# A change to a kernel

A Trainium2 kernel in raw Bass. Each change is traced through the code before it is run; then its result is given, and at the end why.

## The inputs

From the reference program:

~~~python
D_MODEL = 1024
BATCH = 1
SEQ = 1024
DEPTH = 2
CHUNK = 64
SSD_HEADS = 16
SSD_HEAD_DIM = 64
SSD_INNER = SSD_HEADS * SSD_HEAD_DIM
SSD_GROUPS = 2
SSD_STATE = 128
SSD_CONV = 4
SSD_CHUNK = CHUNK
SSD_CONV_DIM = SSD_INNER + 2 * SSD_GROUPS * SSD_STATE
SGU_BLOCK = 128
SGU_GROUPS = 8
SGU_WIDTH = 1024
SGU_GROUP_DIM = SGU_WIDTH // SGU_GROUPS
EVEN_IN = SSD_INNER + SSD_CONV_DIM + SSD_HEADS + 2 * SGU_WIDTH
EVEN_MIX = SSD_INNER + SGU_WIDTH
DIFF_HEADS = 8
DIFF_HEAD_DIM = 64
DIFF_V_DIM = 2 * DIFF_HEAD_DIM
DIFF_QK = DIFF_HEADS * 2 * DIFF_HEAD_DIM
Q_BLOCK = 128
D_FF = 4 * D_MODEL
DEEPNORM_ALPHA = (2 * DEPTH) ** 0.25
DEEPNORM_BETA = (8 * DEPTH) ** -0.25
N_EVEN = (DEPTH + 1) // 2
N_ODD = DEPTH // 2
LN_EPS = 1e-5
kernel_name = 'hybrid_ssd_sgu_diffattn_deepnorm'
~~~

The reference program's inputs, by name, type and shape:

~~~text
x: float32 [1, 1024, 1024]
even_w_in: float32 [1, 1024, 4624]
even_conv_w: float32 [1, 4, 1536]
even_conv_b: float32 [1, 1536]
even_dt_bias: float32 [1, 16]
even_a_log: float32 [1, 16]
even_d: float32 [1, 16]
even_ssd_norm_w: float32 [1, 1024]
even_sgu_ln_g: float32 [1, 1024]
even_sgu_ln_b: float32 [1, 1024]
even_sgu_w: float32 [1, 8, 128, 128]
even_sgu_b: float32 [1, 8, 128]
even_w_out: float32 [1, 2048, 1024]
odd_w_qkv: float32 [1, 1024, 3072]
odd_lambda_q1: float32 [1, 64]
odd_lambda_k1: float32 [1, 64]
odd_lambda_q2: float32 [1, 64]
odd_lambda_k2: float32 [1, 64]
odd_subln_w: float32 [1, 128]
odd_w_out: float32 [1, 1024, 1024]
ln_mix_g: float32 [2, 1024]
ln_mix_b: float32 [2, 1024]
ln_ffn_g: float32 [2, 1024]
ln_ffn_b: float32 [2, 1024]
mlp_w_up: float32 [2, 1024, 4096]
mlp_w_down: float32 [2, 4096, 1024]
~~~

## The kernel

This version passes the check below. Parts that the changes do not touch are left out, as marked.

~~~python
import math
from contextlib import ExitStack, contextmanager
import concourse.bass as bass
from concourse import mybir
F32 = mybir.dt.float32
F32R = mybir.dt.float32r
ALU = mybir.AluOpType
ACT = mybir.ActivationFunctionType
P = 128
D = 1024
SEQ = 1024
KT = D // P
TT = SEQ // P
HALF = 512
F_FF = 4 * D
HEADS = 16
HPT = 2
GROUPS = 2
TPG = KT // GROUPS
CONV = 4
CHUNK = 64
QK = D
SGU_G = 8
DIFF_H = 8
ALPHA = 4.0 ** 0.25
EPS = 1e-5
LAMBDA_INIT = 0.8 - 0.6 * math.exp(-0.3)
SCALE = 64 ** -0.5
NEG = -1e30
SHARED = 46400 // 4 + TT * D
COL_Z, COL_X = 0, D
COL_B = 2 * D
COL_C = COL_B + GROUPS * P
COL_DT = COL_C + GROUPS * P
COL_U = COL_DT + HEADS
COL_V = COL_U + D
N_DT, N_SSD = 0, 1
SSD_TILES = 2 + 2 * TPG
N_SGU = N_SSD + GROUPS * SSD_TILES
N_MLP0 = N_SGU + SGU_G
N_ATT = N_MLP0 + F_FF // P
N_MLP1 = N_ATT + 3 * DIFF_H
N_END = N_MLP1 + F_FF // P
Q_SSD = 0
Q_V = Q_SSD + KT
Q_SGU = Q_V + KT
Q_MLP0 = Q_SGU + SGU_G
Q_ATT = Q_MLP0 + F_FF // P
Q_MLP1 = Q_ATT + DIFF_H
Q_END = Q_MLP1 + F_FF // P
D_SSD = 0
D_SGU = D_SSD + KT // 2
D_MLP0 = D_SGU + SGU_G // 2
D_MLP1 = D_MLP0 + F_FF // P // 2
D_END = D_MLP1 + F_FF // P // 2
H_SGU = KT
H_MLP0 = H_SGU + SGU_G
H_MLP1 = H_MLP0 + F_FF // P
ROW_CW, ROW_CB, ROW_NW, ROW_SUB = 0, CONV * 12, CONV * 12 + 12, CONV * 12 + 20
ROWS = ROW_SUB + 1
SMALL = 11
DA, ACS, DT, DECAY, CHUNKDECAY = range(5)
ORDER = [7, 0, 6, 1, 5, 2, 4, 3]
BLOCKS = TT + 1
GROUP = ((0, 1, 6, 7), (2, 3, 4, 5))
UP_AT = {0: (0, 0), 1: (0, 1), 2: (1, 0), 3: (1, 1), 5: (2, 0), 7: (2, 1)}
UNITS = [(s, b) for gr in GROUP for s in gr for b in range(2)]
UNITS_AT = {0: (0, 0), 1: (0, 3), 2: (3, 6), 3: (6, 8), 4: (8, 10), 5: (10, 12), 6: (12, 14), 7: (14, 16)}
class Chain:
    def __init__(self, eng, sem):
        self.eng, self.sem, self.k, self.off = eng, sem, 0, 0
    def __call__(self, ins):
        ins.then_inc(self.sem, 1)
        self.k += 1
        self.eng.wait_ge(self.sem, self.off + self.k)
    @contextmanager
    def loop(self, times, steps):
        with self.eng.Fori(0, times) as i:
            off, k = self.off, self.k
            if steps:
                self.off = self.off + i * steps
            yield i
            assert self.k - k == steps, (self.k - k, steps)
            self.off, self.k = off, k + steps * times
class Index:
    def __init__(self, at, off=0, half=0):
        self.at, self.off, self.half = at, off, half
    def __add__(self, k):
        return Index(self.at + k, self.off, self.half)
    def count(self, k, per=1):
        return self.off * per + (self.at * per + k)
    @property
    def slot(self):
        return self.at % 2
    def filled(self):
        return self.half * 16 + 16 * (self.at // 2 + 1)
def build(nc, t, out):
    with ExitStack() as ctx:
        program(nc, ctx, t, out)
def program(nc, ctx, t, out):
    def sb(name, shape, dt=F32, at=None):
        return (at or ctx).enter_context(nc.sbuf_tensor(name, shape, dt))
    def sem(name):
        return ctx.enter_context(nc.semaphore(name))
    act_hi = sb("act_hi", [P, KT, SEQ], F32R)
    act_lo = sb("act_lo", [P, KT, SEQ], F32R)
# ... lines 107 to 112 left out
    wd_hi = sb("wd_hi", [P, 2, D], F32R)
    wd_lo = sb("wd_lo", [P, 2, D], F32R)
    ident = sb("ident", [P, P])
    ones = sb("ones", [P, P])
    feat = sb("feat", [P, ROWS])
    skip = sb("skip", [P, KT])
    stats = sb("stats", [P, 2, 2, 6])
    moments = sb("moments", [P, 2, 4])
    rms = sb("rms", [P, GROUPS, TT])
    lam = sb("lam", [P, 8])
    cols = sb("cols", [P, 8])
    spare = sb("spare", [P, 1])
    inv0 = sb("inv0", [P, 2, TT])
    ostat = sb("ostat", [P, 3, TT])
    def share(*tensors, at=None):
        at = at or ctx
        return [sb(name, shape, dt, at) for name, shape, dt in tensors]
    at = ExitStack()
    big, = share(("big", [P, TT, D], F32), at=at)
# ... lines 132 to 163 left out
    acc = sb("acc", [P, TT, D])
# ... lines 165 to 168 left out
    up_ps = [ctx.enter_context(nc.psum_tensor(f"up_ps{i}", [P, SEQ], F32)) for i in range(2)]
    dn_ps = [ctx.enter_context(nc.psum_tensor(f"dn_ps{i}", [P, SEQ], F32)) for i in range(2)]
# ... lines 171 to 173 left out
    acc_in = sem("acc_in")
# ... lines 175 to 183 left out
    dn_free = sem("dn_free")
    hid_rounded = sem("hid_rounded")
    hid_ready = sem("hid_ready")
    tr_done = sem("tr_done")
    tr_rounded = sem("tr_rounded")
    tr_split = sem("tr_split")
    acc_ready = sem("acc_ready")
    ln_in = sem("ln_in")
    ln_var = sem("ln_var")
    ln_std = sem("ln_std")
    ln_done = sem("ln_done")
    dve_step = sem("dve_step")
    act_step = sem("act_step")
    par_t = sem("par_t")
    feat_ready = sem("feat_ready")
# ... lines 199 to 233 left out
    v_evac = sem("v_evac")
# ... lines 235 to 253 left out
    du_free = sem("du_free")
# ... lines 255 to 272 left out
    def halves(x):
        return x.rearrange("p (b n) -> p b n", b=2)
    def eight(ps):
        return ps[:, :].rearrange("p (k n) -> p k n", k=KT)
    def mlp_load(eng, load, l, n0):
        with eng.Fori(0, F_FF // P // 2) as i:
            for u in range(2):
                load(Index(n0 + u, i * 2, i), t["mlp_w_up"][l], (i * 2 + u) * P)
    def mlp_strips(eng, strip, l, q0):
        with eng.Fori(0, F_FF // P // 2) as i:
            for u in range(2):
                strip(Index(q0 + u, i * 2, i), t["mlp_w_down"][l], i * 2 * P + u * P)
    def ln_load(eng, number, gname, bname, l):
        eng.wait_ge(ln_done, TT * number)
        eng.dma_start(gam[:, :], t[gname][l].partition_broadcast(P)).then_inc(ln_in, 16)
        eng.dma_start(bet[:, :], t[bname][l].partition_broadcast(P)).then_inc(ln_in, 16)
    def wait_piece(eng, p):
        if p % 4 == 3:
            eng.wait_ge(v_done, TT * (p // 4 + 1))
        else:
            eng.wait_ge(v_piece, p // 4 * 3 + p % 4 + 1)
    def ebuf(s):
        w = (s + 1) * P
        return slice(0, w) if s >= 4 else slice(BLOCKS * P - w, BLOCKS * P)
    def four(ps):
        return ps.rearrange("p (k n) -> p k n", k=4)
    def hid_group(hid, gr):
        pairs = hid[:, 0, :].rearrange("p (a n) -> p a n", n=2 * P)
        return pairs[:, 0:4:3, :] if gr == 0 else pairs[:, 1:3, :]
    def group_ps(ps, gr):
        return ps.rearrange("p (a n) -> p a n", n=2 * P)
    block = ctx.enter_context(nc.Block())
    @block.sync
    def _(sp_):
        def load(n, w, col):
            if n.at >= 2:
                sp_.wait_ge(wu_split, n.count(-1))
            sp_.dma_start(wu_raw[:, n.slot], w.rearrange("(k p) n -> p k n", p=P)[:, :, bass.ds(col, P)]
                          ).then_inc(wu_in[n.slot], 16)
        for i in range(4):
            sp_.dma_start(big[:, 2 * i:2 * i + 2, :], x_tok[:, 2 * i:2 * i + 2, :]).then_inc(x_in[i], 16)
        load(Index(N_DT), w_in, COL_DT)
        for g in range(GROUPS):
# ... lines 316 to 336 left out
        def strip(q, w, row):
            if q.at >= 2:
                pool.wait_ge(wd_split, q.count(-1))
            pool.dma_start(wd_raw[:, q.slot], w[bass.ds(row, P), :]).then_inc(wd_in[q.slot], 16)
# ... lines 341 to 351 left out
        for dst, src in small:
# ... lines 353 to 393 left out
        def att_strip(q, row):
            pool.wait_ge(wd_split, q.count(0))
            pool.dma_start(wd_raw[:, 0], w_out1[bass.ds(row, P), :]).then_inc(wd_in[q.slot], 16)
# ... lines 397 to 405 left out
    def _(pe):
        mm = nc.tensor.matmul
        def three(ps, hi, lo, mhi, mlo, start, stop):
            mm(ps, hi, mhi, start=start, stop=False)
            mm(ps, hi, mlo, start=False, stop=False)
            return mm(ps, lo, mhi, start=False, stop=stop)
        def up(n):
            pe.wait_ge(wu_split, n.count(1))
            for b in range(2):
                if n.at >= 2:
                    pe.wait_ge(up_free, n.count(b - 3, 2))
                for k in range(KT):
                    cut = slice(b * HALF, (b + 1) * HALF)
                    last = three(up_ps[n.slot][:, cut], wu_hi[:, n.slot, k, :], wu_lo[:, n.slot, k, :],
                                 act_hi[:, k, cut], act_lo[:, k, cut], k == 0, k == KT - 1)
                last.then_inc(up_done, 1)
        def down(d, width, q, h):
            pe.wait_ge(wd_split, q.count(width))
            for s in range(TT):
                if 8 * d.at + s >= 2:
                    pe.wait_ge(dn_free, d.count(s - 1, TT))
                for c in range(width):
                    if s == 0:
# ... lines 429 to 432 left out
                            cut = slice(b * HALF, (b + 1) * HALF)
                            last = mm(dn_ps[s % 2][:, cut], st[:, row, tok], mv[:, w, cut],
                                      start=(c == 0 and (st, mv) == (hid_hi, wd_hi)),
                                      stop=(c == width - 1 and st is hid_lo))
                last.then_inc(dn_done, 1)
        def transposes(src, number):
            for s in range(TT):
                if s >= 2:
                    pe.wait_ge(tr_split, TT * number + s - 1)
                if number == 0:
                    pe.wait_ge(x_in[s // 2], 16)
                else:
                    pe.wait_ge(ln_done, TT * number + s + 1)
                for k in range(KT):
                    last = nc.tensor.transpose(up_ps[s % 2][:, k * P:(k + 1) * P], src[:, s, k * P:(k + 1) * P],
                                               ident[:, :])
                last.then_inc(tr_done, 1)
            pe.wait_ge(tr_split, TT * (number + 1))
        pe.wait_ge(consts, 7)
        transposes(big, 0)
        pe.wait_ge(small_in, 16 * SMALL)
        nc.tensor.transpose(dn_ps[0][:, 0:ROWS], rows[:, :], ident[0:ROWS, 0:ROWS])
        pe.wait_ge(feat_ready, 1)
        nc.tensor.transpose(dn_ps[0][:, HALF:HALF + KT], d_rep[:, :], ident[0:KT, 0:KT]).then_inc(par_t, 1)
        up(Index(N_DT))
        pe.wait_ge(up_free, 2)
# ... lines 459 to 468 left out
        for g in range(GROUPS):
# ... lines 470 to 484 left out
            with pe.Fori(0, TPG) as j:
                J = Index(g * TPG, j)
                xn = Index(n + 2, j * 2, j)
                def running_sums(head, ps):
                    for c in range(TT):
                        last = mm(ps[:, c * P:(c + 1) * P], parj[:, c, DA, head:head + 1].broadcast_to([P, P]),
                                  upper[:, :], start=True, stop=True, skip_group_check=True)
                    last.then_inc(cum_done, 1)
# ... lines 493 to 573 left out
        def mlp(n0, q0, d0, h0):
            with pe.Fori(0, F_FF // P // 2) as i:
                for u in range(2):
                    up(Index(n0 + u, i * 2, i))
                down(Index(d0, i), 2, Index(q0, i * 2, i), Index(h0, i * 2))
# ... lines 579 to 583 left out
        def up_half(n, b):
            if b == 0:
                pe.wait_ge(wu_split, n.count(1))
            pe.wait_ge(up_free, n.count(b, 2))
            for k in range(KT):
                last = three(fill_ps, wu_hi[:, n.slot, k, :], wu_lo[:, n.slot, k, :],
                             act_hi[:, k, b * HALF:(b + 1) * HALF], act_lo[:, k, b * HALF:(b + 1) * HALF],
                             k == 0, k == KT - 1)
            last.then_inc(up_done, 1)
        def scores(parity, k):
            s = ORDER[k]
            width = (s + 1) * P
            (qh, ql), (kh, kl) = qs[parity], ks[parity]
            for m in range(2):
                d = slice(m * 64, (m + 1) * 64)
                for at in range(0, width, HALF):
                    cut = slice(at, min(at + HALF, width))
                    last = three(dn_ps[m][:, cut], qh[d, s * P:(s + 1) * P], ql[d, s * P:(s + 1) * P],
                                 kh[d, cut], kl[d, cut], True, True)
            last.then_inc(s_done, 1)
        def units(H, at, to):
            for x in range(at, to):
                s, b = UNITS[x]
                pe.wait_ge(du_free, H.count(x, 2 * TT)) if H.at or x else None
                for st, mv in ((hid_hi, wd_hi), (hid_hi, wd_lo), (hid_lo, wd_hi)):
                    last = mm(unit_ps, st[:, 0, s * P:(s + 1) * P], mv[:, 0, b * HALF:(b + 1) * HALF],
                              start=(mv is wd_hi and st is hid_hi), stop=(st is hid_lo))
                last.then_inc(du_done, 1)
        def sums_of_squares(H, gr):
            pe.wait_ge(osq_done, H.count(gr + 1, 2))
            for c in range(4):
                last = mm(unit_ps[:, c:c + 1], osq[:, c * P:(c + 1) * P], ones[:, 0:1], start=True, stop=True,
                          skip_group_check=True)
            last.then_inc(osum_done, 1)
        def head(H, parity, n, down, more):
            prev = H + -1
            for k in range(TT):
                s = ORDER[k]
                K = k
# ... lines 623 to 693 left out
        last_head = Index(DIFF_H - 1)
        pe.wait_ge(du_free, last_head.count(0, 2 * TT))
        sums_of_squares(last_head, 1)
        pe.wait_ge(os_dve, last_head.count(2, 2))
        pe.wait_ge(wd_split, Q_MLP1)
        units(last_head, 0, 2 * TT)
# ... lines 700 to 702 left out
    def _(act):
        fn = nc.scalar.activation
        def round_up_weights(n):
            act.wait_ge(wu_in[n.slot], n.filled())
            if n.at >= 2:
                act.wait_ge(up_done, n.count(-2, 2))
            fn(wu_hi[:, n.slot], wu_raw[:, n.slot], ACT.Copy).then_inc(wu_rounded, 1)
        def round_strip(q):
            act.wait_ge(wd_in[q.slot], q.filled())
            fn(wd_hi[:, q.slot], wd_raw[:, q.slot], ACT.Copy).then_inc(wd_rounded, 1)
        def round_act(number, s):
            act.wait_ge(tr_done, TT * number + s + 1)
            fn(act_hi[:, :, s * P:(s + 1) * P], eight(up_ps[s % 2]), ACT.Copy).then_inc(tr_rounded, 1)
        def deviation(number, s):
            act.wait_ge(ln_var, TT * number + s + 1)
            m = moments[:, s % 2, 2:3]
            fn(m, m, ACT.Sqrt).then_inc(ln_std, 1)
        round_up_weights(Index(N_DT))
        for s in range(TT):
            round_act(0, s)
        act.wait_ge(par_t, 1)
        act.wait_ge(lam_dve, 1)
        fn(lam[:, 0:2], lam[:, 0:2], ACT.Exp).then_inc(lam_act, 1)
        fn(feat[:, :], dn_ps[0][:, 0:ROWS], ACT.Copy)
        fn(skip[:, :], dn_ps[0][:, HALF:HALF + KT], ACT.Copy).then_inc(feat_done, 1)
        round_up_weights(Index(N_DT + 1))
        for b in range(2):
            act.wait_ge(up_done, b + 1)
            fn(dtT[:, b * HALF:(b + 1) * HALF], up_ps[0][0:HEADS, b * HALF:(b + 1) * HALF], ACT.Identity,
               bias=dtb[:, 0:1]).then_inc(up_free, 1)
        act.wait_ge(dt_tok, 1)
        fn(sp[:, 0, :], dn_ps[1][:, 0:P], ACT.Abs).then_inc(act_step, 1)
        act.wait_ge(act_step, 1)
        fn(sp[:, 1, :], sp[:, 0, :], ACT.Exp, scale=-1.0).then_inc(sp_act, 1)
        fn(a_row[:, :], a_row[:, :], ACT.Exp).then_inc(sp_act, 1)
        act.wait_ge(sp_dve, 1)
# ... lines 739 to 742 left out
        def conv_in(n, conv):
            for b in range(2):
                act.wait_ge(up_done, n.count(b + 1, 2))
                if b == 0 and conv.at >= 1:
                    act.wait_ge(conv_done, conv.count(0))
                fn(cin[:, CONV - 1 + b * HALF:CONV - 1 + (b + 1) * HALF], up_ps[n.slot][:, b * HALF:(b + 1) * HALF],
                   ACT.Copy).then_inc(up_free, 1)
        def silu_conv(conv, x):
            act.wait_ge(conv_done, conv.count(1))
            fn(x, x, ACT.Silu).then_inc(silu_done, 1)
        act.wait_ge(par_ready, 2)
        for g in range(GROUPS):
# ... lines 755 to 763 left out
            with act.Fori(0, TPG) as j:
                J = Index(g * TPG, j)
# ... lines 766 to 771 left out
                for head in range(HPT):
                    if head == 1:
                        for b in range(2):
                            act.wait_ge(up_done, (xn + 1).count(b + 1, 2))
                            fn(big[:, bass.ds(j + g * TPG, 1), b * HALF:(b + 1) * HALF],
                               up_ps[0][:, b * HALF:(b + 1) * HALF].unsqueeze(1), ACT.Silu).then_inc(up_free, 1)
                    act.wait_ge(cum_done, J.count(head + 1, HPT))
                    if head:
# ... lines 780 to 786 left out
        for j in range(KT):
            if j >= 2:
                act.wait_ge(ysq_used, j - 1)
            fn((mt, c_dec)[j % 2][:, :], big[:, j, :], ACT.Square).then_inc(ysq, 1)
        act.wait_ge(rms_var, 1)
        fn(rms[:, :, :], rms[:, :, :], ACT.Sqrt).then_inc(rms_std, 1)
        for c in range(2):
            round_strip(Index(Q_SSD + c))
        act.wait_ge(acc_in, 16)
        for s in range(TT):
            fn(acc[:, s, :], acc[:, s, :], ACT.Copy, scale=ALPHA).then_inc(acc_ready, 1)
        for m in range(KT // 2):
            if m:
                act.wait_ge(dn_done, TT * (D_SSD + m))
            for c in range(2):
                j = 2 * m + c
                if m:
                    round_strip(Index(Q_SSD + j))
                fn(hid_hi[:, c, :], big[:, j, :], ACT.Copy, scale=feat[:, ROW_NW + j:ROW_NW + j + 1]
                   ).then_inc(hid_rounded, 1)
        def v_out(b):
            for s in range(TT):
                act.wait_ge(v_done, b * TT + s + 1)
                ps = (up_ps, dn_ps)[s // 4][s % 4 // 2][:, (s % 2) * HALF:(s % 2 + 1) * HALF]
                fn(big[:, s, b * HALF:(b + 1) * HALF], ps, ACT.Gelu).then_inc(v_evac, 1)
        for p in range(KT):
            if p < 2:
                act.wait_ge(dn_done, TT * D_SGU)
            else:
                wait_piece(act, p - 2)
# ... lines 817 to 822 left out
        with act.Fori(0, SGU_G // 2) as i:
            for u in range(2):
                n = Index(N_SGU + u, i * 2, i)
                h = Index(KT + u, i * 2)
                round_up_weights(n + 1)
                act.wait_ge(dn_done, Index(D_SGU, i).count(0, TT))
                round_strip(Index(Q_SGU + u, i * 2, i))
                act.wait_ge(hid_ready, h.count(0))
# ... lines 831 to 834 left out
                act.wait_ge(uy_ready, Index(u, i * 2).count(1))
                fn(hid_hi[:, u, :], u_t[:, :], ACT.Copy).then_inc(hid_rounded, 1)
        def mlp(n0, q0, d0, h0, l):
            def turn(i, last):
                for u in range(2):
                    n = Index(n0 + u, i * 2, i)
                    h = Index(h0 + u, i * 2)
                    tile = Index(l * (F_FF // P) + u, i * 2)
                    if not (last and u):
                        round_up_weights(n + 1)
                    act.wait_ge(dn_done, Index(d0, i).count(0, TT))
                    round_strip(Index(q0 + u, i * 2, i))
                    act.wait_ge(hid_ready, h.count(0))
                    for b in range(2):
                        cut = slice(b * HALF, (b + 1) * HALF)
                        act.wait_ge(up_done, n.count(b + 1, 2))
                        fn(relu_h[:, b, :], up_ps[n.slot][:, cut], ACT.Relu).then_inc(up_free, 1)
                        act.wait_ge(up_free, n.count(b + 1, 2))
                        fn(hid_hi[:, u, cut], relu_h[:, b, :], ACT.Square).then_inc(sq_rounded, 1)
            turns = F_FF // P // 2
            with act.Fori(0, turns - l) as i:
                turn(i, False)
            if l:
                turn(turns - 1, True)
        def norm(number):
            deviation(number, 0)
            for s in range(TT):
                if s + 1 < TT:
                    deviation(number, s + 1)
                if number < 4:
                    round_act(number, s)
                    fn(acc[:, s, :], acc[:, s, :], ACT.Copy, scale=ALPHA).then_inc(acc_ready, 1)
        norm(1)
        mlp(N_MLP0, Q_MLP0, D_MLP0, H_MLP0, 0)
        norm(2)
        pt_ps, o_ps = up_ps[0][:, 0:HALF], up_ps[0][:, HALF:SEQ]
        fill_ps = up_ps[1][:, 0:HALF]
        def half_out(n, c, b, parity):
            if c < 2:
                act.wait_ge(up_done, (n + c).count(b + 1, 2))
                fn((qs, ks)[c][parity][0][:, b * HALF:(b + 1) * HALF], fill_ps, ACT.Copy).then_inc(qkv_rounded, 1)
        def weights(H, k, parity):
            act.wait_ge(negmax, H.count(k + 1, TT))
            for m in range(2):
                e = e01[:, m, ebuf(ORDER[k])]
                last = fn(e, e, ACT.Exp, bias=cols[:, 2 + m:3 + m], scale=SCALE, accum_out=cols[:, 4 + m:5 + m])
            last.then_inc(e_done, 1)
        def group_out(H, gr):
            act.wait_ge(o_done, H.count(gr + 1, 2))
            fn(osq, o_ps, ACT.Square).then_inc(osq_done, 1)
            fn(hid_group(hid_hi, gr), group_ps(o_ps, gr), ACT.Copy, scale=feat[:, ROW_SUB:ROW_SUB + 1]
               ).then_inc(hid_rounded_att, 1)
        def deviations(H):
            act.wait_ge(os_ready, H.count(1))
            fn(ostat[:, 1, :], ostat[:, 1, :], ACT.Sqrt).then_inc(os_std, 1)
# ... lines 890 to 919 left out
        def round_att_strip(H):
            q = Index(Q_ATT + H.at, H.off, H.half)
            act.wait_ge(wd_in[q.slot], q.filled())
            fn(wd_hi[:, 0], wd_raw[:, 0], ACT.Copy).then_inc(wd_rounded, 1)
# ... lines 924 to 933 left out
        last_head = Index(DIFF_H - 1)
        head(last_head, 1, Index(N_MLP1), True, False, True)
        group_out(last_head, 1)
        deviations(last_head)
        act.wait_ge(du_done, last_head.count(0, 2 * TT))
        round_att_strip(last_head)
        norm(3)
# ... lines 941 to 943 left out
    def _(dve):
        ts, tt, stt = nc.vector.tensor_scalar, nc.vector.tensor_tensor, nc.vector.scalar_tensor_tensor
        step = Chain(dve, dve_step)
        def split_up_weights(n):
            dve.wait_ge(wu_rounded, n.count(1))
            tt(wu_lo[:, n.slot], wu_raw[:, n.slot], wu_hi[:, n.slot], ALU.subtract).then_inc(wu_split, 1)
        def split_strip(q):
            dve.wait_ge(wd_rounded, q.count(1))
            tt(wd_lo[:, q.slot], wd_raw[:, q.slot], wd_hi[:, q.slot], ALU.subtract).then_inc(wd_split, 1)
        def split_act(number, s):
            dve.wait_ge(tr_rounded, TT * number + s + 1)
            cut = slice(s * P, (s + 1) * P)
            tt(act_lo[:, :, cut], eight(up_ps[s % 2]), act_hi[:, :, cut], ALU.subtract).then_inc(tr_split, 1)
        def add_down(d, scale=None):
            for s in range(TT):
                dve.wait_ge(dn_done, d.count(s + 1, TT))
                if d.at:
                    dve.wait_ge(dn_free, d.count(s - TT + 1, TT))
                if scale is None:
                    ins = tt(acc[:, s, :], dn_ps[s % 2][:, :], acc[:, s, :], ALU.add)
                else:
                    ins = stt(acc[:, s, :], dn_ps[s % 2][:, :], scale(s), acc[:, s, :], ALU.mult, ALU.add)
                ins.then_inc(dn_free, 1)
        def norm(number, src, gain, bias):
            def variance(s):
                m = moments[:, s % 2]
                for b in range(2):
                    last = nc.vector.bn_stats(stats[:, s % 2, b, :], src[:, s, b * HALF:(b + 1) * HALF])
                step(last)
                step(nc.vector.bn_aggr(m[:, 0:2], stats[:, s % 2].rearrange("p b c -> p (b c)")))
                ts(m[:, 2:3], m[:, 1:2], EPS, None, ALU.add).then_inc(ln_var, 1)
            if number:
                dve.wait_ge(*{1: (dn_free, TT * D_MLP0), 2: (dn_free, TT * D_MLP1), 3: (du_free, 2 * TT * DIFF_H),
                               4: (dn_free, TT * D_END)}[number])
            else:
                dve.wait_ge(v_evac, 2 * TT)
            variance(0)
            dve.wait_ge(ln_in, 32 * (number + 1))
            for s in range(TT):
                if s + 1 < TT:
                    variance(s + 1)
                m = moments[:, s % 2]
                dve.wait_ge(ln_std, TT * number + s + 1)
                step(nc.vector.reciprocal(m[:, 3:4], m[:, 2:3]))
                step(ts(src[:, s, :], src[:, s, :], m[:, 0:1], m[:, 3:4], ALU.subtract, ALU.mult))
                step(tt(src[:, s, :], src[:, s, :], gain[:, :], ALU.mult))
                tt(src[:, s, :], src[:, s, :], bias[:, :], ALU.add).then_inc(ln_done, 1)
                if s and 0 < number < 4:
                    split_act(number, s - 1)
            if 0 < number < 4:
                split_act(number, TT - 1)
        dve.wait_ge(small_in, 16 * SMALL)
        for i in range(2):
            last = nc.vector.tensor_tensor_reduce(lrow[:, 2 * i, :], lrow[:, 2 * i, :], lrow[:, 2 * i + 1, :], 1.0, 0.0,
                                                  ALU.mult, ALU.add, lam[:, i:i + 1])
# ... lines 999 to 1009 left out
        dve.wait_ge(sp_act, 1)
        ts(one_e, e, 1.0, None, ALU.add).then_inc(sp_dve, 1)
        dve.wait_ge(sp_dve, 1)
        step(ts(rest, one_e, -1.0, None, ALU.add))
# ... lines 1014 to 1021 left out
        def ch(x):
            return x.rearrange("p (c h) -> p c h", h=HEADS)
# ... lines 1024 to 1032 left out
        def feature_params(tile):
            step(nc.vector.tensor_copy(parf[:, 0:CONV + 1], feat[:, 0:ROW_NW].rearrange("p (k f) -> p k f", f=12)
                                       [:, :, bass.ds(tile, 1)].squeeze(2)))
        def conv(n, x):
            dve.wait_ge(up_free, n.count(2, 2))
            step(ts(x, cin[:, 0:SEQ], parf[:, 0:1], parf[:, CONV:CONV + 1], ALU.mult, ALU.add))
            for k in range(1, CONV):
                ins = stt(x, cin[:, k:k + SEQ], parf[:, k:k + 1], x, ALU.mult, ALU.add)
                step(ins) if k < CONV - 1 else ins.then_inc(conv_done, 1)
        dve.wait_ge(par_ready, 2)
        step(nc.vector.memset(cin[:, 0:CONV - 1], 0.0))
        for g in range(GROUPS):
# ... lines 1045 to 1054 left out
            with step.loop(TPG, 11) as j:
                J = Index(g * TPG, j)
# ... lines 1057 to 1065 left out
                for head in range(HPT):
# ... lines 1067 to 1074 left out
                    if head == 0:
# ... lines 1076 to 1083 left out
                        for c in range(2, TT):
                            for hh in range(HPT):
                                hs = slice(hh * 64, (hh + 1) * 64)
                                ins = stt(state[:, c, hs], state[:, c - 1, hs],
                                          parj[:, c - 1, CHUNKDECAY, hh:hh + 1],
                                          up_ps[1][:, (c - 1) * P + hh * 64:(c - 1) * P + (hh + 1) * 64],
                                          ALU.mult, ALU.add)
                            step(ins) if c < TT - 1 else ins.then_inc(scan_done, 1)
                    dve.wait_ge(mexp_done, J.count(head + 1, HPT))
                    tt(mt[:, :], mt[:, :], cb[:, :], ALU.mult)
                    dve.wait_ge(cexp_done, J.count(head + 1, HPT))
                    tt(c_dec[:, :], c_dec[:, :], cT[:, :], ALU.mult).then_inc(mc_ready, 1)
                dve.wait_ge(y_done, J.count(HPT, HPT))
                stt(xsT[:, :], xsT[:, :], parf[:, 5:6], up_ps[0][:, :], ALU.mult, ALU.add).then_inc(y_read, 1)
                dve.wait_ge(y_read, J.count(g + 2))
                dve.wait_ge(up_free, (xn + 1).count(2, 2))
                y = big[:, bass.ds(j + g * TPG, 1), :].squeeze(1)
                tt(y, y, xsT[:, :], ALU.mult).then_inc(yg_ready, 1)
        dve.wait_ge(ysq_used, KT)
        ts(rms[:, :, :].rearrange("p g s -> p (g s)"), dn_ps[0][:, 0:GROUPS * TT], 1.0 / (TPG * P), EPS,
           ALU.mult, ALU.add).then_inc(rms_var, 1)
        dve.wait_ge(rms_std, 1)
        nc.vector.reciprocal(rms[:, :, :], rms[:, :, :]).then_inc(rms_ready, 1)
        dve.wait_ge(rms_ready, 1)
        for m in range(KT // 2):
            for c in range(2):
# ... lines 1110 to 1112 left out
                stt(hid_lo[:, c, :], big[:, j, :], feat[:, ROW_NW + j:ROW_NW + j + 1], hid_hi[:, c, :],
                    ALU.mult, ALU.subtract).then_inc(hid_ready, 1)
            if m == 0:
                dve.wait_ge(acc_ready, TT)
            add_down(Index(D_SSD + m), lambda s: rms[:, m // 2, s:s + 1])
        for p in range(KT):
            split_strip(Index(Q_V + p))
        norm(0, big, vgam, vbet)
        step(nc.vector.memset(wsT[64:P, 0:64], 0.0))
        with dve.Fori(0, SGU_G // 2) as i:
            for u in range(2):
                n = Index(N_SGU + u, i * 2, i)
                g = Index(u, i * 2)
                split_up_weights(n + 1)
                split_strip(Index(Q_SGU + u, i * 2, i))
                dve.wait_ge(ws_t, g.count(1))
                nc.vector.tensor_copy(wsT[0:64, :], dn_ps[0][0:64, 0:P])
                nc.vector.tensor_copy(wsT[64:P, 64:P], dn_ps[0][64:P, 64:P]).then_inc(ws_ready, 1)
                dve.wait_ge(up_free, n.count(2, 2))
                dve.wait_ge(mix_done, g.count(1))
                tt(u_t[:, :], u_t[:, :], dn_ps[1][:, :], ALU.mult).then_inc(uy_ready, 1)
                dve.wait_ge(hid_rounded, Index(KT + u, i * 2).count(1))
                tt(hid_lo[:, u, :], u_t[:, :], hid_hi[:, u, :], ALU.subtract).then_inc(hid_ready, 1)
            add_down(Index(D_SGU, i))
        norm(1, acc, gam, bet)
        def mlp(n0, q0, d0, l):
            dve.wait_ge(acc_ready, TT * (1 + n0_round[n0]))
            def turn(i, last):
                for u in range(2):
                    n = Index(n0 + u, i * 2, i)
                    tile = Index(l * (F_FF // P) + u, i * 2)
                    if not (last and u):
                        split_up_weights(n + 1)
                    split_strip(Index(q0 + u, i * 2, i))
                    for b in range(2):
                        cut = slice(b * HALF, (b + 1) * HALF)
                        dve.wait_ge(up_free, n.count(b + 1, 2))
                        tt(sq_h[:, b, :], relu_h[:, b, :], relu_h[:, b, :], ALU.mult).then_inc(sq_done, 1)
                        dve.wait_ge(sq_done, tile.count(b + 1, 2))
                        dve.wait_ge(sq_rounded, tile.count(b + 1, 2))
                        ins = tt(hid_lo[:, u, cut], sq_h[:, b, :], hid_hi[:, u, cut], ALU.subtract)
                    ins.then_inc(hid_ready, 1)
                add_down(Index(d0, i))
            turns = F_FF // P // 2
            with dve.Fori(0, turns - l) as i:
                turn(i, False)
            if l:
                turn(turns - 1, True)
        n0_round = {N_MLP0: 1, N_MLP1: 3}
        mlp(N_MLP0, Q_MLP0, D_MLP0, 0)
        norm(2, acc, gam, bet)
        dve.wait_ge(tab_iota, 1)
        step(ts(e01[:, 0, 0:SEQ], tab[:, :], -0.5 / SCALE, None, ALU.mult))
        step(stt(tab[:, :], tab[:, :], 0.5 / SCALE, e01[:, 0, 0:SEQ], ALU.mult, ALU.min))
# ... lines 1167 to 1169 left out
        def half_out(n, H, c, b, parity):
            cut = slice(b * HALF, (b + 1) * HALF)
            if c < 2:
                hi, lo = (qs, ks)[c][parity]
                dve.wait_ge(qkv_rounded, H.count(2 * c + b + 1, 4))
                tt(lo[:, cut], fill_ps, hi[:, cut], ALU.subtract).then_inc(up_free, 1)
            else:
                dve.wait_ge(up_done, (n + c).count(b + 1, 2))
                nc.vector.tensor_copy(vT[:, cut], fill_ps).then_inc(up_free, 1)
        def biased(H, k):
            w = (ORDER[k] + 1) * P
            dve.wait_ge(s_done, H.count(k + 1, TT))
            nc.vector.memset(spare[:, :], 0.0)
            for m in range(2):
                last = nc.vector.tensor_tensor_reduce(e01[:, m, ebuf(ORDER[k])], dn_ps[m][:, 0:w], tab[:, SEQ - w:SEQ],
                                                      1.0, -3e38, ALU.add, ALU.max, cols[:, m:m + 1])
            last.then_inc(s_biased, 1)
            dve.wait_ge(s_biased, H.count(k + 1, TT))
            ts(cols[:, 2:4], cols[:, 0:2], -SCALE, None, ALU.mult).then_inc(negmax, 1)
        def combine(H, k, parity):
            s = ORDER[k]
            dve.wait_ge(e_done, H.count(k + 1, TT))
            nc.vector.reciprocal(inv0[:, parity, s:s + 1], cols[:, 4:5])
            step(nc.vector.reciprocal(cols[:, 6:7], cols[:, 5:6]))
            step(stt(cols[:, 7:8], cols[:, 4:5], lam[:, 3:4], cols[:, 6:7], ALU.mult, ALU.mult))
            stt(e01[:, 0, ebuf(s)], e01[:, 1, ebuf(s)], cols[:, 7:8], e01[:, 0, ebuf(s)], ALU.mult, ALU.add
                ).then_inc(attn_ready, 1)
        def group_lo(H, gr):
            dve.wait_ge(hid_rounded_att, H.count(gr + 1, 2))
            stt(hid_group(hid_lo, gr), group_ps(o_ps, gr), feat[:, ROW_SUB:ROW_SUB + 1], hid_group(hid_hi, gr),
                ALU.mult, ALU.subtract).then_inc(o_read, 1)
        def group_sums(H, gr, parity):
            at = 4 * gr
            dve.wait_ge(osum_done, H.count(gr + 1, 2))
            for lo in range(2):
                g2 = GROUP[gr][2 * lo]
                step(tt(ostat[:, 0, g2:g2 + 2], unit_ps[:, 2 * lo:2 * lo + 2], inv0[:, parity, g2:g2 + 2], ALU.mult))
                last = tt(ostat[:, 0, g2:g2 + 2], ostat[:, 0, g2:g2 + 2], inv0[:, parity, g2:g2 + 2], ALU.mult)
            last.then_inc(os_dve, 1)
        def factors(H, parity):
            dve.wait_ge(os_dve, H.count(2, 2))
            ts(ostat[:, 1, :], ostat[:, 0, :], 1.0 / P, EPS, ALU.mult, ALU.add).then_inc(os_ready, 1)
            dve.wait_ge(os_std, H.count(1))
            step(nc.vector.reciprocal(ostat[:, 1, :], ostat[:, 1, :]))
            step(stt(ostat[:, 2, :], ostat[:, 1, :], 1.0 - LAMBDA_INIT, inv0[:, parity, :], ALU.mult, ALU.mult))
        def units(H, at, to):
            for x in range(at, to):
                s, b = UNITS[x]
                cut = slice(b * HALF, (b + 1) * HALF)
                dve.wait_ge(du_done, H.count(x + 1, 2 * TT))
                if H.at:
                    dve.wait_ge(du_free, (H + -1).count(x + 1, 2 * TT))
                stt(acc[:, s, cut], unit_ps, ostat[:, 2, s:s + 1], acc[:, s, cut], ALU.mult, ALU.add
                    ).then_inc(du_free, 1)
        def split_att_strip(H):
            dve.wait_ge(wd_rounded, Index(Q_ATT + H.at, H.off).count(1))
            tt(wd_lo[:, 0], wd_raw[:, 0], wd_hi[:, 0], ALU.subtract).then_inc(wd_split, 1)
# ... lines 1227 to 1276 left out
        combine(Index(0), 0, 0)
        dve.wait_ge(acc_ready, 3 * TT)
        head(Index(0), 0, Index(N_ATT + 3), False, True, False)
        with step.loop(DIFF_H // 2 - 1, 46) as i:
            for u in range(2):
                head(Index(1 + u, i * 2), 1 - u, Index(N_ATT + 6 + 3 * u, i * 6, i * 3), True, True, True)
        last_head = Index(DIFF_H - 1)
        head(last_head, 1, Index(N_MLP1), True, False, True)
        group_lo(last_head, 1)
        group_sums(last_head, 1, 1)
        factors(last_head, 1)
        split_att_strip(last_head)
        units(last_head, 0, 2 * TT)
        norm(3, acc, gam, bet)
        mlp(N_MLP1, Q_MLP1, D_MLP1, 1)
        norm(4, acc, gam, bet)
_INS = ['x', 'even_w_in', 'even_conv_w', 'even_conv_b', 'even_dt_bias', 'even_a_log', 'even_d', 'even_ssd_norm_w',
        'even_sgu_ln_g', 'even_sgu_ln_b', 'even_sgu_w', 'even_sgu_b', 'even_w_out', 'odd_w_qkv', 'odd_lambda_q1',
        'odd_lambda_k1', 'odd_lambda_q2', 'odd_lambda_k2', 'odd_subln_w', 'odd_w_out', 'ln_mix_g', 'ln_mix_b',
        'ln_ffn_g', 'ln_ffn_b', 'mlp_w_up', 'mlp_w_down']
def kernel(**inputs):
# ... lines 1298 to 1302 left out
    for name in _INS:
        a = np.ascontiguousarray(inputs[name])
        arrays[f"in_{name}"] = a
        aps[name] = nc.dram_tensor(f"in_{name}", a.shape, mybir.dt.from_np(a.dtype), kind="ExternalInput").ap()
    out = nc.dram_tensor("out", arrays["in_x"].shape, F32, kind="ExternalOutput").ap()
# ... lines 1308 to 1311 left out
~~~

## The check

Each version is built for the chip and then run in the instruction-level simulator with its race detector on. The run must end, and the outputs must be finite and agree with the reference within bounds. A version can fail by a data race, a semaphore race, a deadlock, NaN or inf, wrong values, a read of memory that it has not written, or a refusal by the build. The simulator fills memory that was never written with NaN and refuses most reads of bytes that still belong to an earlier tile.

## Change 1, to the kernel above

~~~diff
--- before.py
+++ after.py
@@ -116,8 +116,8 @@
     ones = sb("ones", [P, P])
     feat = sb("feat", [P, ROWS])
     skip = sb("skip", [P, KT])
-    stats = sb("stats", [P, 2, 2, 6])
-    moments = sb("moments", [P, 2, 4])
+    stats = sb("stats", [P, TT, 2, 6])
+    moments = sb("moments", [P, TT, 4])
     rms = sb("rms", [P, GROUPS, TT])
     lam = sb("lam", [P, 8])
     cols = sb("cols", [P, 8])
@@ -189,6 +189,7 @@
     tr_split = sem("tr_split")
     acc_ready = sem("acc_ready")
     ln_in = sem("ln_in")
+    stats_done = sem("stats_done")
     ln_var = sem("ln_var")
     ln_std = sem("ln_std")
     ln_done = sem("ln_done")
@@ -286,6 +287,8 @@
         eng.wait_ge(ln_done, TT * number)
         eng.dma_start(gam[:, :], t[gname][l].partition_broadcast(P)).then_inc(ln_in, 16)
         eng.dma_start(bet[:, :], t[bname][l].partition_broadcast(P)).then_inc(ln_in, 16)
+    def ln_order(number):
+        return [s for gr in GROUP for s in gr] if number == 3 else list(range(TT))
     def wait_piece(eng, p):
         if p % 4 == 3:
             eng.wait_ge(v_done, TT * (p // 4 + 1))
@@ -436,15 +439,15 @@
                                       stop=(c == width - 1 and st is hid_lo))
                 last.then_inc(dn_done, 1)
         def transposes(src, number):
-            for s in range(TT):
-                if s >= 2:
-                    pe.wait_ge(tr_split, TT * number + s - 1)
+            for x, s in enumerate(ln_order(number)):
+                if x >= 2:
+                    pe.wait_ge(tr_split, TT * number + x - 1)
                 if number == 0:
                     pe.wait_ge(x_in[s // 2], 16)
                 else:
-                    pe.wait_ge(ln_done, TT * number + s + 1)
+                    pe.wait_ge(ln_done, TT * number + x + 1)
                 for k in range(KT):
-                    last = nc.tensor.transpose(up_ps[s % 2][:, k * P:(k + 1) * P], src[:, s, k * P:(k + 1) * P],
+                    last = nc.tensor.transpose(up_ps[x % 2][:, k * P:(k + 1) * P], src[:, s, k * P:(k + 1) * P],
                                                ident[:, :])
                 last.then_inc(tr_done, 1)
             pe.wait_ge(tr_split, TT * (number + 1))
@@ -710,12 +713,13 @@
         def round_strip(q):
             act.wait_ge(wd_in[q.slot], q.filled())
             fn(wd_hi[:, q.slot], wd_raw[:, q.slot], ACT.Copy).then_inc(wd_rounded, 1)
-        def round_act(number, s):
-            act.wait_ge(tr_done, TT * number + s + 1)
-            fn(act_hi[:, :, s * P:(s + 1) * P], eight(up_ps[s % 2]), ACT.Copy).then_inc(tr_rounded, 1)
-        def deviation(number, s):
-            act.wait_ge(ln_var, TT * number + s + 1)
-            m = moments[:, s % 2, 2:3]
+        def round_act(number, x):
+            act.wait_ge(tr_done, TT * number + x + 1)
+            s = ln_order(number)[x]
+            fn(act_hi[:, :, s * P:(s + 1) * P], eight(up_ps[x % 2]), ACT.Copy).then_inc(tr_rounded, 1)
+        def deviation(number, x):
+            act.wait_ge(ln_var, TT * number + x + 1)
+            m = moments[:, ln_order(number)[x], 2:3]
             fn(m, m, ACT.Sqrt).then_inc(ln_std, 1)
         round_up_weights(Index(N_DT))
         for s in range(TT):
@@ -792,9 +796,6 @@
         fn(rms[:, :, :], rms[:, :, :], ACT.Sqrt).then_inc(rms_std, 1)
         for c in range(2):
             round_strip(Index(Q_SSD + c))
-        act.wait_ge(acc_in, 16)
-        for s in range(TT):
-            fn(acc[:, s, :], acc[:, s, :], ACT.Copy, scale=ALPHA).then_inc(acc_ready, 1)
         for m in range(KT // 2):
             if m:
                 act.wait_ge(dn_done, TT * (D_SSD + m))
@@ -804,6 +805,10 @@
                     round_strip(Index(Q_SSD + j))
                 fn(hid_hi[:, c, :], big[:, j, :], ACT.Copy, scale=feat[:, ROW_NW + j:ROW_NW + j + 1]
                    ).then_inc(hid_rounded, 1)
+            if m == 0:
+                act.wait_ge(acc_in, 16)
+                for s in range(TT):
+                    fn(acc[:, s, :], acc[:, s, :], ACT.Copy, scale=ALPHA).then_inc(acc_ready, 1)
         def v_out(b):
             for s in range(TT):
                 act.wait_ge(v_done, b * TT + s + 1)
@@ -857,12 +862,11 @@
             if l:
                 turn(turns - 1, True)
         def norm(number):
-            deviation(number, 0)
-            for s in range(TT):
-                if s + 1 < TT:
-                    deviation(number, s + 1)
-                if number < 4:
-                    round_act(number, s)
+            for x in range(TT):
+                deviation(number, x)
+            if number < 4:
+                for x, s in enumerate(ln_order(number)):
+                    round_act(number, x)
                     fn(acc[:, s, :], acc[:, s, :], ACT.Copy, scale=ALPHA).then_inc(acc_ready, 1)
         norm(1)
         mlp(N_MLP0, Q_MLP0, D_MLP0, H_MLP0, 0)
@@ -950,11 +954,22 @@
         def split_strip(q):
             dve.wait_ge(wd_rounded, q.count(1))
             tt(wd_lo[:, q.slot], wd_raw[:, q.slot], wd_hi[:, q.slot], ALU.subtract).then_inc(wd_split, 1)
-        def split_act(number, s):
-            dve.wait_ge(tr_rounded, TT * number + s + 1)
+        def split_act(number, x):
+            dve.wait_ge(tr_rounded, TT * number + x + 1)
+            s = ln_order(number)[x]
             cut = slice(s * P, (s + 1) * P)
-            tt(act_lo[:, :, cut], eight(up_ps[s % 2]), act_hi[:, :, cut], ALU.subtract).then_inc(tr_split, 1)
-        def add_down(d, scale=None):
+            tt(act_lo[:, :, cut], eight(up_ps[x % 2]), act_hi[:, :, cut], ALU.subtract).then_inc(tr_split, 1)
+        def half_stats(s, b, src):
+            nc.vector.bn_stats(stats[:, s, b, :], src[:, s, b * HALF:(b + 1) * HALF]).then_inc(stats_done, 1)
+        def variance(number, x, src, first=0):
+            s = ln_order(number)[x]
+            m = moments[:, s]
+            for b in range(first, 2):
+                half_stats(s, b, src)
+            dve.wait_ge(stats_done, 2 * (TT * number + x + 1))
+            step(nc.vector.bn_aggr(m[:, 0:2], stats[:, s].rearrange("p b c -> p (b c)")))
+            ts(m[:, 2:3], m[:, 1:2], EPS, None, ALU.add).then_inc(ln_var, 1)
+        def add_down(d, scale=None, norm=None):
             for s in range(TT):
                 dve.wait_ge(dn_done, d.count(s + 1, TT))
                 if d.at:
@@ -964,32 +979,22 @@
                 else:
                     ins = stt(acc[:, s, :], dn_ps[s % 2][:, :], scale(s), acc[:, s, :], ALU.mult, ALU.add)
                 ins.then_inc(dn_free, 1)
+                if norm and s:
+                    dve.wait_ge(dn_free, d.count(s, TT))
+                    variance(norm, s - 1, acc)
+            if norm:
+                dve.wait_ge(dn_free, d.count(TT, TT))
+                variance(norm, TT - 1, acc)
         def norm(number, src, gain, bias):
-            def variance(s):
-                m = moments[:, s % 2]
-                for b in range(2):
-                    last = nc.vector.bn_stats(stats[:, s % 2, b, :], src[:, s, b * HALF:(b + 1) * HALF])
-                step(last)
-                step(nc.vector.bn_aggr(m[:, 0:2], stats[:, s % 2].rearrange("p b c -> p (b c)")))
-                ts(m[:, 2:3], m[:, 1:2], EPS, None, ALU.add).then_inc(ln_var, 1)
-            if number:
-                dve.wait_ge(*{1: (dn_free, TT * D_MLP0), 2: (dn_free, TT * D_MLP1), 3: (du_free, 2 * TT * DIFF_H),
-                               4: (dn_free, TT * D_END)}[number])
-            else:
-                dve.wait_ge(v_evac, 2 * TT)
-            variance(0)
             dve.wait_ge(ln_in, 32 * (number + 1))
-            for s in range(TT):
-                if s + 1 < TT:
-                    variance(s + 1)
-                m = moments[:, s % 2]
-                dve.wait_ge(ln_std, TT * number + s + 1)
-                step(nc.vector.reciprocal(m[:, 3:4], m[:, 2:3]))
-                step(ts(src[:, s, :], src[:, s, :], m[:, 0:1], m[:, 3:4], ALU.subtract, ALU.mult))
-                step(tt(src[:, s, :], src[:, s, :], gain[:, :], ALU.mult))
-                tt(src[:, s, :], src[:, s, :], bias[:, :], ALU.add).then_inc(ln_done, 1)
-                if s and 0 < number < 4:
-                    split_act(number, s - 1)
+            for x, s in enumerate(ln_order(number)):
+                m = moments[:, s]
+                dve.wait_ge(ln_std, TT * number + x + 1)
+                nc.vector.reciprocal(m[:, 3:4], m[:, 2:3])
+                step(stt(src[:, s, :], src[:, s, :], m[:, 0:1], gain[:, :], ALU.subtract, ALU.mult))
+                stt(src[:, s, :], src[:, s, :], m[:, 3:4], bias[:, :], ALU.mult, ALU.add).then_inc(ln_done, 1)
+                if x and 0 < number < 4:
+                    split_act(number, x - 1)
             if 0 < number < 4:
                 split_act(number, TT - 1)
         dve.wait_ge(small_in, 16 * SMALL)
@@ -1117,9 +1122,17 @@
             add_down(Index(D_SSD + m), lambda s: rms[:, m // 2, s:s + 1])
         for p in range(KT):
             split_strip(Index(Q_V + p))
+            if p > KT // 2:
+                for s in range((p - 5) * 3, min((p - 4) * 3, TT)):
+                    dve.wait_ge(v_evac, s + 1)
+                    half_stats(s, 0, big)
+        for s in range(TT):
+            dve.wait_ge(v_evac, TT + s + 1)
+            half_stats(s, 1, big)
+            variance(0, s, big, 2)
         norm(0, big, vgam, vbet)
         step(nc.vector.memset(wsT[64:P, 0:64], 0.0))
-        with dve.Fori(0, SGU_G // 2) as i:
+        def sgu(i, norm):
             for u in range(2):
                 n = Index(N_SGU + u, i * 2, i)
                 g = Index(u, i * 2)
@@ -1133,15 +1146,18 @@
                 tt(u_t[:, :], u_t[:, :], dn_ps[1][:, :], ALU.mult).then_inc(uy_ready, 1)
                 dve.wait_ge(hid_rounded, Index(KT + u, i * 2).count(1))
                 tt(hid_lo[:, u, :], u_t[:, :], hid_hi[:, u, :], ALU.subtract).then_inc(hid_ready, 1)
-            add_down(Index(D_SGU, i))
+            add_down(Index(D_SGU, i), norm=norm)
+        with dve.Fori(0, SGU_G // 2 - 1) as i:
+            sgu(i, None)
+        sgu(SGU_G // 2 - 1, 1)
         norm(1, acc, gam, bet)
         def mlp(n0, q0, d0, l):
             dve.wait_ge(acc_ready, TT * (1 + n0_round[n0]))
-            def turn(i, last):
+            def turn(i, last=False):
                 for u in range(2):
                     n = Index(n0 + u, i * 2, i)
                     tile = Index(l * (F_FF // P) + u, i * 2)
-                    if not (last and u):
+                    if not (last and u and l):
                         split_up_weights(n + 1)
                     split_strip(Index(q0 + u, i * 2, i))
                     for b in range(2):
@@ -1152,12 +1168,11 @@
                         dve.wait_ge(sq_rounded, tile.count(b + 1, 2))
                         ins = tt(hid_lo[:, u, cut], sq_h[:, b, :], hid_hi[:, u, cut], ALU.subtract)
                     ins.then_inc(hid_ready, 1)
-                add_down(Index(d0, i))
+                add_down(Index(d0, i), norm=2 + 2 * l if last else None)
             turns = F_FF // P // 2
-            with dve.Fori(0, turns - l) as i:
-                turn(i, False)
-            if l:
-                turn(turns - 1, True)
+            with dve.Fori(0, turns - 1) as i:
+                turn(i)
+            turn(turns - 1, last=True)
         n0_round = {N_MLP0: 1, N_MLP1: 3}
         mlp(N_MLP0, Q_MLP0, D_MLP0, 0)
         norm(2, acc, gam, bet)
@@ -1286,7 +1301,13 @@
         group_sums(last_head, 1, 1)
         factors(last_head, 1)
         split_att_strip(last_head)
-        units(last_head, 0, 2 * TT)
+        for x in range(TT):
+            units(last_head, 2 * x, 2 * x + 2)
+            if x:
+                dve.wait_ge(du_free, last_head.count(2 * x, 2 * TT))
+                variance(3, x - 1, acc)
+        dve.wait_ge(du_free, 2 * TT * DIFF_H)
+        variance(3, TT - 1, acc)
         norm(3, acc, gam, bet)
         mlp(N_MLP1, Q_MLP1, D_MLP1, 1)
         norm(4, acc, gam, bet)
~~~

### Trace

1. The hunks, in order.
   - `stats` and `moments` grow from 2 slots to TT = 8 slots.
   - The semaphore `stats_done` is new.
   - `ln_order(number)` is new: `GROUP` order for 3, natural order otherwise.
   - PE `transposes`, ACT `round_act` and `deviation`, and DVE `split_act` separate position `x` (`up_ps[x % 2]`, counts) from tile `s`.
   - The ACT scaling of `acc` moves behind the first two `hid_hi` writes.
   - ACT `norm` issues all deviations first.
   - DVE gets `half_stats` and `variance(number, x, src, first)`, and `add_down` gets `norm=`.
   - DVE `norm` fuses its four passes into two `stt`.
   - In the V phase, `half_stats(s, 0, big)` runs in the strip loop, then `half_stats(s, 1, big)` and `variance(0, s, big, 2)`.
   - SGU and MLP peel their last turn. The last head interleaves `units` with `variance(3, ...)`.

2. Space. `stats` goes from 24 to 96 floats and `moments` from 8 to 32 floats per partition, 384 bytes more in all. The growth is small and the total cannot be formed from the printed lines.

3. Moved `acc` scaling. On ACT at m = 0, c = 0 and 1 write `hid_hi`, then `act.wait_ge(acc_in, 16)` and eight `acc_ready` increments follow. Could this lock? DVE at m = 0 needs `hid_rounded` for `hid_lo`, then `dve.wait_ge(acc_ready, TT)`. ACT reaches the scaling without any DVE `add_down`, and its next wait, `dn_done` at 8, stands after the scaling. No cycle appears.

4. Peeled turns. `sgu(3, 1)` gives `Index(N_SGU + u, 6, 3)`, the values that the loop trip i = 3 had. In `add_down`, d = Index(4, 3), so `d.count(TT, TT)` = 24 + 32 + 8 = 64 = TT * D_MLP0, the removed wait's constant. In MLP with l = 0, `not (last and u and l)` is true for every u, so `split_up_weights(n + 1)` keeps the full count that ACT's unpeeled loop supplies. With l = 1 only the last one is dropped, on both engines. `step` is called only in the peeled turns, so the `Fori` bodies hold no `Chain` increment.

5. `variance` inside `add_down`. At s = 1 the wait is `dn_free` at `d.count(1, TT)`, the increment of tile 0's add, and then tile 0 is read. At s = 7 it covers tile 6, and tile 7 has its own wait. `acc` is therefore complete before each `bn_stats`.

6. Order for number 3. `ln_order(3)` = [0, 1, 6, 7, 2, 3, 4, 5], and `UNITS` takes two halves per tile in that order. At x = 1 the wait is `last_head.count(2, 16)`, which covers both halves of tile 0. The last wait is 2 * TT * DIFF_H = 128, the removed constant. `transposes`, `round_act` and `split_act` share bank `x % 2` and count x + 1, and PE waits `tr_split` at 24 + x - 1 before reusing a bank. The three engines agree.

7. Fused norm. `(x - mean) * gain`, then `* rstd + bias`, equals the old result. `m[:, 3:4]` is written by a bare `reciprocal` and read as a pointer scalar by the second `stt`. Is that read stale? The first `stt` lies between them and is waited on by `step`. The Trainium skill page on VectorE says that one intervening DVE op removes the stale scalar read and that the queue is strict FIFO; this read is ordered here by the wait of `step` on the first `stt`, a DVE op later than the `reciprocal`. The mean comes from a stepped `bn_aggr`, and `m[:, 2:3]` is covered by `ln_std`.

8. ACT `norm`. All eight deviations wait for `ln_var` values that DVE raises before it enters its own `norm`, so they cannot wait on `ln_done`. `round_act` then follows `tr_done`. No lock.

9. `stats_done` for numbers 1 to 4. Suppose 16 increments stand from number 0. For number 1, x = 0, two `bn_stats` bring 18, and the wait is 2 * (8 + 0 + 1) = 18. For x = 7 it is 32 against 32. Each wait there names the newest increment, so `bn_aggr` follows both of its writes.

10. `stats_done` for number 0. The increments do not come in the same order here. The strip loop runs `half_stats(s, 0, big)`: p = 5 gives s = 0..2, p = 6 gives s = 3..5, p = 7 gives range(6, 8), s = 6, 7. After it the semaphore heads for 8, all from half 0.
   - s = 0: `dve.wait_ge(v_evac, 9)`, then `half_stats(0, 1, big)`, which is increment 9. `variance(0, 0, big, 2)` loops over `range(2, 2)`, so nothing more is issued. Its wait is 2 * (0 + 0 + 1) = 2.
   - Value 2 is met by the half-0 `bn_stats` of tiles 0 and 1, so the wait says nothing about increment 9.
   - Next, `nc.vector.bn_aggr(m[:, 0:2], stats[:, 0]...)` reads `stats[:, 0, 1, :]`, the bytes that increment 9's instruction writes.

11. Middle and last trips. At s = 3 the half-1 write is increment 12 and the wait is 8. At s = 6 it is 15 against 14. At s = 7 it is 16 against 16, the only trip where the wait covers the write. So trips 0 to 6 have an uncovered read after write.

12. Does anything else order the pair? Between `half_stats(s, 1, big)` and `bn_aggr` stand only the `stats_done` wait and no other DVE instruction. The `step` of the previous trip's `bn_aggr` was issued before this `bn_stats`. `v_evac` is raised by ACT before the write. The Trainium skill page on VectorE states that DRAIN does not make a same-engine read-after-write safe and that a semaphore is needed; strict issue order is not completion. The removed code had `step(last)` at exactly this place. The pair is unordered.

13. V-phase waits. Could `dve.wait_ge(v_evac, s + 1)` at p = 5 lock? `v_out(0)` needs `v_done` up to 8, which `wait_piece` ties to pieces 0 to 3, and strips 0 to 5 are split by then. ACT's placement of `v_out` is partly left out, so nothing is concluded against it.

14. Weighing. Everything before the V phase closes. The first fault met is in the number 0 statistics: `bn_aggr` at s = 0 reads `stats[:, 0, 1, :]` behind a wait for 2 when 9 is needed. All `stats_done` increments come from one in-order engine, so the fault is a missing order on memory rather than rival increments on the semaphore. The forecast is a data race on `stats` between `bn_stats` and `bn_aggr`, present on every schedule. A stale or NaN read of the never-written half would be the same fault seen another way.

Verdict before the run: it fails with a data race (chance of passing: 5 in 100).

### Result

The version failed with a data race.

~~~text
RaceCondition: Single-core race (core 0)
READ(stats) without proper synchronization with prior op WRITE(stats) which is DVE instruction #494, but this READ is only synchronized with DVE instructions through #491.
Prior Instruction I-7121 : DVE BNStats wait:S[v_evac]>=9 out=[dt.float32@stats_set+6:[[96, 128], [1, 6]]] in=[dt.float32@big_set+512:[[8192, 128], [1, 512]]]  update:S[stats_done]++1
Current Instruction I-7123 : DVE BNStatsAggregate wait:S[stats_done]>=2 out=[dt.float32@moments_set:[[32, 128], [1, 2]]] in=[dt.float32@stats_set:[[96, 128], [1, 12]]]  update:S[dve_step]++1
~~~

## Trying a fix

Step 10 found this: I-7121 (`v_evac` >= 9) is increment 9 of `stats_done`, and I-7123 waits only for 2. For number 0 the wait has to be `TT + x + 1`; steps 9 and 11 bound the mend to `variance`, the only printed wait on this semaphore.

~~~diff
--- before.py
+++ after.py
@@ -967,5 +967,5 @@
             for b in range(first, 2):
                 half_stats(s, b, src)
-            dve.wait_ge(stats_done, 2 * (TT * number + x + 1))
+            dve.wait_ge(stats_done, 2 * (TT * number + x + 1) if number else TT + x + 1)
             step(nc.vector.bn_aggr(m[:, 0:2], stats[:, s].rearrange("p b c -> p (b c)")))
             ts(m[:, 2:3], m[:, 1:2], EPS, None, ALU.add).then_inc(ln_var, 1)
~~~

In number 0 the waits become 9 to 16, each naming the half-1 `bn_stats` just issued, so both halves are complete before `bn_aggr`. Every counted increment is issued before its wait, so no lock arises, and numbers 1 to 4 keep 18 to 80. The remaining risk is a fault hidden behind this first stop, in the fused norm, the peeled turns or the reordered third norm. Their printed counts close, so passing is likely. Chance of passing: 88 in 100.

The patched version passed the check.

The run confirms the count: with `TT + x + 1` the check passes and no second fault shows. The patched version was not run on a chip. The patch cures the fault: it waits for the half-1 write that `bn_aggr` reads, and keeps the first halves issued ahead and every other part of the change. A wait of `TT + s + 1` placed before `variance(0, s, big, 2)` would serve too, though no run tested it.

## Why change 1 failed

The rule comes from the Trainium skill's VectorE page: issue order does not protect a read after write on one engine when nothing stands between the two. To order the pair, a wait on the engine's own compute increments must reach that of the writer or of a later compute instruction on the same engine; older ones that fill the count prove nothing. Before the change, `step(last)` at this place supplied that wait. A chip is exposed too: the page reports stale same-engine reads in such adjacent pairs, though this pair was not run there.

The trace in hindsight. Steps 10 to 12 decided it: a wait for 2 against increment 9, and no other DVE instruction or wait ordering the pair.

Step 1 is false in "fuses its four passes into two `stt`": the old code made three passes over `src` (one `ts`, two `tt`), the remaining instruction, the reciprocal on `moments`, is kept.

Step 7 misplaces "the queue is strict FIFO": the pages on TensorE and PSUM say it, not the VectorE page, which does give the intervening-op remedy.

Step 12 is too strict in "a semaphore is needed": by the VectorE page, one intervening DVE op or forced strict ordering also removes the hazard, as step 7 had used. The printed lines show neither here.

Step 13 leans on ACT's left-out placement of `v_out`. The patched version keeps that order, the moved `acc` scaling, the peeled turns and the fused norm, so the check accepts them together.

To carry over. When some increments of a counting semaphore are issued ahead in a separate loop, recount each wait against the increment of the write it must cover. A formula right for paired issue (2 per tile) is too low for every tile but the last once all first halves come first.
